# A change to a kernel

A Trainium2 kernel in raw Bass. Each change is traced through the code before it is run; then its result is given, and at the end why.

## The inputs

From the reference program:

~~~python
D_MODEL = 2048
BATCH = 1
SEQ = 128
DEPTH = 1
DEC_BATCH = 1
DEC_SEQ = 256
PAST_LEN = 128
GRID_W = 64
N_HEADS = 16
N_KV_HEADS = 4
HEAD_DIM = D_MODEL // N_HEADS
Q_WIDTH = N_HEADS * HEAD_DIM
KV_WIDTH = N_KV_HEADS * HEAD_DIM
HY_WIDTH = D_MODEL // 2
HY_SHORT_K = 3
HY_EMB_DIM = 33
HY_FILTER_HIDDEN = 64
HY_FAST_DECAY = 0.3
HY_SLOW_DECAY = 1.5
HY_DECAY_TARGET = 1e-2
N_BRANCH = 2
IN_WIDTH = Q_WIDTH + 2 * KV_WIDTH + 3 * HY_WIDTH + N_BRANCH * D_MODEL
N_EXPERTS = 16
EXPERT_FF = D_MODEL // 2
CAPACITY_FACTOR = 2
Q_BLOCK = 128
ROPE_THETA = 10000.0
NORM_EPS = 1e-6
kernel_name = 'hybrid_diffusion_attn_hyena_ec_step'
~~~

The reference program's inputs, by name, type and shape:

~~~text
x_prompt: float32 [1, 128, 2048]
x_sample: float32 [1, 256, 2048]
cache_k_ctx: float32 [1, 1, 128, 4, 128]
cache_v_ctx: float32 [1, 1, 128, 4, 128]
c: float32 [1, 2048]
c_ctx: float32 [2048]
w_ada: float32 [1, 2048, 12288]
b_ada: float32 [1, 12288]
g_pre_mix: float32 [1, 2048]
g_post_mix: float32 [1, 2048]
g_pre_ffn: float32 [1, 2048]
g_post_ffn: float32 [1, 2048]
w_in: float32 [1, 2048, 10240]
q_norm_g: float32 [1, 128]
k_norm_g: float32 [1, 128]
w_attn_o: float32 [1, 2048, 2048]
hy_conv_w: float32 [1, 3, 3072]
hy_conv_b: float32 [1, 3072]
hy_f1_w: float32 [1, 33, 64]
hy_f1_b: float32 [1, 64]
hy_sin_freq: float32 [1, 64]
hy_f2_w: float32 [1, 64, 64]
hy_f2_b: float32 [1, 64]
hy_f3_w: float32 [1, 64, 2048]
hy_skip: float32 [1, 1024]
w_hy_o: float32 [1, 1024, 2048]
w_out: float32 [1, 2048, 2048]
w_router: float32 [1, 2048, 16]
w_exp_gate: float32 [1, 16, 2048, 1024]
w_exp_up: float32 [1, 16, 2048, 1024]
w_exp_down: float32 [1, 16, 1024, 2048]
~~~

## The kernel

This version passes the check below. Parts that the changes do not touch are left out, as marked.

~~~python
from contextlib import ExitStack
import math
import numpy as np
import concourse.bass as bass
from concourse import mybir
F32 = mybir.dt.float32
ALU = mybir.AluOpType
ACT = mybir.ActivationFunctionType
AX_X = mybir.AxisListType.X
ds = bass.ds
P = 128
D = 2048
KT = D // P
NC_ = 512
HK = 8
# ... lines 16 to 18 left out
MT = T // P
# ... lines 20 to 24 left out
HYT = HYW // P
HYH = HYT // 2
PAIRS = range(2, 12)
PAST = 128
NE = 16
FF = D // 2
CAPC, CAPL = 2 * TC // NE, 2 * TL // NE
SLOTS = CAPC + CAPL
EPS = 1e-6
# ... lines 34 to 53 left out
def build(nc, x_prompt, x_sample, cache_k, cache_v, cols, w_ada, w_in_first, w_in, qk_g, w_attn_o, f1_w, f_vec, f2_w,
# ... lines 55 to 57 left out
    with ctx:
# ... lines 59 to 62 left out
        def view(t, off, *dims):
            n = int(np.prod(dims))
            v = t[:, off:off + n]
            if len(dims) == 1:
                return v
            names = "abcd"[:len(dims)]
            return v.rearrange(f"p ({' '.join(names)}) -> p {' '.join(names)}",
                               **{k: d for k, d in zip(names[1:], dims[1:])})
        ring_t = sb("ring", 4 * HK * NC_)
        RA, RB, RC = sb("RA", MT * D), sb("RB", MT * D), sb("RC", MT * D)
        RE, RF = sb("RE", 2 * MT * D), sb("RF", 3072)
        KC = sb("KC", N_COLS + N_TABS)
        MODS = sb("MODS", 192 + 64 + 64)
        SM = sb("SM", 184)
        GX = sb("GX", 2048 + 3840)
        RG, XX = GX[:, 0:2048], GX[:, 2048:5888]
# ... lines 79 to 81 left out
        pieces, pairs = view(ring_t, 0, 8, 2 * FF), view(ring_t, 0, 4, 4 * FF)
# ... lines 83 to 103 left out
        facc = view(RB, 0, MT, D)
# ... lines 105 to 113 left out
        ye = view(RC, 4096, 4, NC_)
# ... lines 115 to 157 left out
        gate_1, gate_row = view(SM, 136, 2, KT), view(RG, 1408, P)
# ... lines 159 to 164 left out
        x_cur = view(RF, 0, KT, SLOTS)
        s_cur = view(RF, 768, T)
        hTe = view(RF, 1152, HK, SLOTS)
        hTe_last = view(RF, 2048, HK, SLOTS)
# ... lines 169 to 175 left out
        cond = view(SM, 60, KT, 2)
# ... lines 177 to 187 left out
        act_s, h_s = view(RF, 1536, NC_), view(RG, 0, 2, NC_)
        ss, ss_out = view(SM, 0, 12), view(SM, 0, 16)
        neghalf = view(SM, 124, 12)
        rstd = view(SM, 24, 12)
        rstd3 = view(SM, 24, MT, 4)
        mx = view(SM, 36, 2, 3)
        nb = view(SM, 42, 2, 3)
        rs = view(SM, 48, 2, 3)
        ri = view(SM, 54, 2, 3)
        AT = (2, 0, 1)
        TILES = (1, 2, 0)
        BY_DVE = (6, 7)
        BY_ACT = [k for k in range(KT) if k not in BY_DVE]
# ... lines 201 to 206 stand in the diff
        HY_B, H0, H1, B_Q0, B_Q, B_S, B_P, B_O = ((4, 5), (2, 3)), (3, 5), (4, 2), 5, 6, (0, 1), (0, 1), 6
        B_T, B_TR1 = (0, 1, 6, 7), (4, 5, 7)
        B_DOWN = ((2, 3), (0, 1), (2, 3), (0, 1))
        A0, A1 = (3, 5), (4, 0)
        MODS_AT = 384
        gate_rows_in = nc.dram_tensor("gate_rows", (2 * KT, P), F32).ap()
        Q_B = (1, 2)
        SEVEN = range(3, 6)
        def bank(b, n=512, off=0, p0=0, p1=P):
            return PS[p0:p1, b, off:off + n]
        def sums_of(b, p0=0, p1=P):
            return bank(7, P, MODS_AT, p0, p1) if 16 <= b < 20 else bank(6, P, 64, p0, p1)
# ... lines 219 to 225 left out
        piece_used, gu_done, down_done = sem("piece_used"), sem("gu_done"), sem("down_done")
# ... lines 227 to 234 left out
        means, roots = sem("means"), sem("roots")
# ... lines 236 to 260 left out
        facc_zero, xe_st, sc_st, e_silu, e_h, e_htr, e_hT, e_yc, e_sc, e_acc = (
            sem(n) for n in ("facc_zero", "xe_st", "sc_st", "e_silu", "e_h", "e_htr", "e_hT", "e_yc", "e_sc",
                             "e_acc"))
        y_half = sem("y_half")
        sumsq4, diag2_ready, g2_bc, g2_used, y_ready = (
            sem(n) for n in ("sumsq4", "diag2_ready", "g2_bc", "g2_used", "y_ready"))
# ... lines 267 to 368 left out
        def _(sp):
# ... lines 370 to 485 left out
            def down_quarter(d, c, r):
                return w_down_last[d, c, r]
            def piece_free(e, q):
# ... lines 489 to 494 left out
                else:
                    sp.wait_ge(down_done, 2 * e + 2)
# ... lines 497 to 554 left out
            def expert(e):
                for q in range(0, PIECES, 2):
                    if q < 6:
                        sp.wait_ge(piece_used, e * RELEASES + (q - 5))
                    elif q == 6:
                        sp.wait_ge(down_done, e * 2)
# ... lines 561 to 565 left out
            def last_two():
                e = NE - 2
                base = e * RELEASES
                for q in range(0, 32, 2):
                    if q < 6:
                        sp.wait_ge(piece_used, base + (q - 5))
                    elif q == 6:
                        sp.wait_ge(down_done, 2 * e)
# ... lines 574 to 581 left out
                for q in range(32, 2 * PIECES):
                    if q < 38:
                        sp.wait_ge(piece_used, base + 14 + (q - q % 2 - 22))
                    elif q < 40:
                        sp.wait_ge(gu_done, 2 * e + 4)
                    elif q % 2 == 0:
# ... lines 588 to 594 stand in the diff
                    load_tile(N_WO + 2 * c + h, w_out, 2 * c + h)
                if c == 1:
                    sp.wait_ge(blocks_used, by_pe(N_WO - 2))
                    load_piece(0, 0, home_of(0, 0))
            first_expert()
            early_expert(1)
# ... lines 601 to 606 left out
            for m in range(MT):
                dst = y_prompt if m == 0 else y_sample[(m - 1) * P:m * P, :]
                for h in range(2):
                    hs = slice(h * (D // 2), (h + 1) * (D // 2))
# ... lines 611 to 614 left out
        def _(pe):
            mm, trp = nc.tensor.matmul, nc.tensor.transpose
            def ada(b, j):
                pe.wait_ge(landed[j], b * 16 + 16)
                for k in range(HK):
                    kk, g = j % 2 * HK + k, k % 4
                    last = mm(bank(5 if j // 2 else 7, p0=32 * g, p1=32 * g + 32), condS[:, kk, :],
                              ring[:, j, k, :], start=kk < 4, stop=kk >= KT - 4)
                last.then_inc(blocks_used, 1)
            def ada_quarter(t, j):
                pe.wait_ge(landed[j], t * 16 + 16)
                for k in range(4):
                    for half in range(2):
                        last = mm(bank(5 if half else 7, p0=32 * k, p1=32 * k + 32), condS[:, 4 * j + k, :],
                                  quarters[:, j, k, half * NC_:(half + 1) * NC_], start=j == 0, stop=j == 3)
                last.then_inc(blocks_used, 1)
            def ada_sums(b, acc=acc_c):
# ... lines 632 to 634 left out
                lo = 30 - 2 * (b - 8)
                for j in range(4):
                    last = mm(sums_of(b, 32 * j, 32 * j + 32), picks[:, lo:lo + 32], acc[0][:, paired(j)],
# ... lines 638 to 713 left out
            def latent_spectrum(n):
                taps, cs, hs = dec if n < 2 else hN, n // 2, slice(n % 2 * NC_, (n % 2 + 1) * NC_)
# ... lines 716 to 943 left out
            def qkv_units(i, j0, j1):
                n, w = qkv_at(i), IN_QKV + 2 * (i - 3)
                wa, wb = ring[:, n % 4], ring[:, (n + 1) % 4]
                lo, hi = slice(0, 2 * P), slice(2 * P, NC_)
# ... lines 948 to 1077 left out
            for t in range(KT):
# ... lines 1079 to 1100 left out
                elif t == 7:
                    pe.wait_ge(gate_cols, 1)
                    pe.wait_ge(sums_read, 9)
                    trp(bank(7, P, MODS_AT, p1=2 * KT), gate_1.rearrange("p c k -> p (c k)"), ident).then_inc(gate_turned, 1)
# ... lines 1105 to 1214 left out
            def out_units(q, j0, j1):
                n, (b0, b1) = N_WO + 2 * q, B_OUT[q]
                wa, wb = ring[:, n % 4], ring[:, (n + 1) % 4]
                lo, hi = slice(0, 2 * P), slice(2 * P, NC_)
# ... lines 1219 to 1340 left out
            def gather_rest(k):
                if k == 0:
                    pe.wait_ge(sel2_ready, 3)
                    pe.wait_ge(e_acc, 3 + 12)
                elif k == 8:
                    pe.wait_ge(e_acc, 3 + 24)
# ... lines 1347 to 1353 left out
            def scatter_matrix(p):
                pe.wait_ge(e_acc, p * 12 + 3)
# ... lines 1356 to 1359 left out
            def scatter(pair, i, m, t, halves=(0, 1)):
                if m == 0:
                    pe.wait_ge(e_yc, pair * 4 + (i + 3))
                for u in halves:
                    n = 2 * t + u
                    pe.wait_ge(e_acc, pair * 12 + n)
                    mm(bank(4 + n % 4), s_cur[0:64 + SLOTS, m * P:(m + 1) * P],
                       ye[0:64 + SLOTS, 2 * i + u, :], start=True, stop=True).then_inc(e_sc, 1)
            def expert(e, pair=None, turn=None, at=LISTED, rest=None, gates=False):
# ... lines 1369 to 1374 left out
                def landing(q):
                    if at >= 3 and q % 2:
                        return
                    home = home_of(at, q)
                    pe.wait_ge(piece_sem(home), (e - at) * 48 + (steps_of(home) * loads_of(at, q) + before_pieces(home)))
                if not first:
                    pe.wait_ge(xe_st, e)
                if pair is not None:
                    pe.wait_ge(sc_st, pair + 1)
                if gates:
                    pe.wait_ge(e_yc, 2 * e)
# ... lines 1386 to 1433 left out
                for k in range(HK):
                    landing(16 + k)
                    for i in range(2):
                        for u in range(2):
                            last = mm(bank(2 + i, p0=64 * u, p1=64 * u + SLOTS), hTe[:, k, :],
                                      part_of(home_of(at, 16 + k), (2 * i + u) * NC_),
                                      start=k == 0, stop=k == HK - 1)
                        if k == HK - 1:
                            last.then_inc(down_done, 1)
                    if k < HK - 1:
                        last.then_inc(piece_used, 1)
            expert(0, at=0)
            expert(1, at=1, turn=0)
            expert(2, at=2, pair=0)
            expert(3, at=3, turn=1, rest=0)
            expert(4, at=4, pair=1)
            expert(5, at=5, turn=2, rest=8)
            pe.wait_ge(gat2_a, KT)
            for p in range(3, NE // 2 - 2):
                expert(p * 2, at=min(p * 2, LISTED), pair=p - 1)
                expert(p * 2 + 1, at=min(p * 2 + 1, LISTED), turn=p)
            expert(NE - 4, pair=NE // 2 - 3)
            expert(NE - 3, turn=NE // 2 - 2, gates=True)
            def last_two():
                e, pair = NE - 2, NE // 2 - 1
                def landing(q):
                    if q % 2 == 0:
                        pe.wait_ge(piece_in[q % 8], (e - LISTED) * 48 + 16 * (loads_of(LISTED, q % 8) + q // 8))
                    elif q >= 32:
                        pe.wait_ge(piece_in[q % 8], 16 * (loads_of(LISTED, q % 8) + q // 8 - 4))
                def gate_up(d, beside):
                    pe.wait_ge(xe_st, e + d)
                    for i in range(KT // 2):
                        q = 16 * d + 2 * i
                        landing(q)
                        landing(q + 1)
                        for k in range(2):
                            kk = 2 * i + k
                            for n in range(2):
                                for u in range(2):
                                    last = mm(bank(n, p0=64 * u, p1=64 * u + SLOTS), x_cur[:, kk, :],
                                              pieces[:, (q + u) % 8, k * FF + n * NC_:k * FF + (n + 1) * NC_],
# ... lines 1476 to 1482 left out
                def hidden_columns(d, n, b):
                    pe.wait_ge(e_h, (e + d) * 2 + (n + 1))
                    for j in range(4):
                        o, src, i_ = bank(b + n, SLOTS, j * SLOTS), h_s[0:SLOTS, n, paired(j)], \
                            ident[0:SLOTS, 0:SLOTS]
                        last = mm(o, src, i_, start=True, stop=True) if j == 0 else trp(o, src, i_)
# ... lines 1489 to 1502 stand in the diff
                    for k in range(4):
                        for u in range(2):
                            last = mm(bank(B_DOWN[c][d], 2 * P, p0=64 * u, p1=64 * u + SLOTS),
                                      (hTe_last if d else hTe)[:, 4 * r + k, :],
                                      pieces[:, q % 8, k * NC_ + u * 2 * P:k * NC_ + (u + 1) * 2 * P],
                                      start=r == 0 and k == 0, stop=r == 1 and k == 3)
                    if r == 1:
                        last.then_inc(down_done, 1)
                    elif c < 2:
                        last.then_inc(piece_used, 1)
                pe.wait_ge(sc_st, pair)
                gate_up(0, lambda t: scatter(pair - 1, t // MT, t % MT, t))
                scatter(pair - 1, 1, 1, 4)
                hidden_columns(0, 0, 2)
                scatter(pair - 1, 1, 2, 5, (0,))
                hidden_columns(0, 1, 2)
                scatter(pair - 1, 1, 2, 5, (1,))
                gate_up(1, lambda t: scatter_matrix(pair) if t == 1 else None)
                pe.wait_ge(e_hT, 2 * e + 2)
                down_part(0, 0, 0)
                down_part(0, 0, 1)
                pe.wait_ge(sc_st, pair + 1)
                hidden_columns(1, 0, 4)
                hidden_columns(1, 1, 4)
# ... lines 1527 to 1533 stand in the diff
                        down_part(c, d, 0)
# ... lines 1535 to 1541 stand in the diff
            A = nc.scalar.activation
            act.dma_start(col, cols).then_inc(small_in, 16)
            act.dma_start(KC[:, N_COLS:N_COLS + N_TABS], tabs).then_inc(small_in, 16)
            def squares(m):
                A(sq_scr, xn[:, m, :], ACT.Square, accum_out=ss[:, m:m + 1]).then_inc(sumsq1, 1)
                act.drain()
            act.wait_ge(x_in, 16)
            squares(0)
            act.wait_ge(f_arg, 1)
            A(arg, arg, ACT.Sin).then_inc(f_sin, 1)
            for m in range(1, MT):
                act.wait_ge(xs_in[m - 1], 16)
                squares(m)
# ... lines 1555 to 1557 left out
            A(xn[:, 0, :], xn[:, 0, :], ACT.Copy, scale=rstd[:, 0:1]).then_inc(xn1_a, 1)
# ... lines 1559 to 1563 left out
            for k in range(1, KT, 2):
                act.wait_ge(tr1, k + 1)
                A(hT[:, k, :], bank(B_TR1[k % 3], T), ACT.Copy).then_inc(tr1_a, 1)
            act.dma_start(dft_t[:, 0:1280], dft[:, 0:1280]).then_inc(dft_in, 16)
            def rows(used, src_bank, dst):
                act.wait_ge(blocks_used, used)
                A(dst, bank(src_bank), ACT.Copy).then_inc(rows_copied, 1)
            def context_spectrum(cs):
                act.wait_ge(f_dft, 2 * cs + 1)
                A(spec[:, 0, cs, 0:NC_], bank(2 * cs), ACT.Copy).then_inc(f_spec_a, 1)
            def even_part(n):
                act.wait_ge(f_dft, 5 + n)
                A(spec[:, 1, n // 2, n % 2 * NC_:(n % 2 + 1) * NC_], bank(2 * (n % 2)), ACT.Copy).then_inc(f_spec_a, 1)
            def rows_together(i):
                act.wait_ge(cols_done, 2 * i + 1)
                A(both_rows, bank(6, P), ACT.Copy).then_inc(rows_copied, 1)
# ... lines 1580 to 1608 left out
            def read_units(which, p, j0, j1):
# ... lines 1610 to 1616 left out
                for j in range(j0, j1):
# ... lines 1618 to 1629 left out
                    else:
                        A(to[j], bank(b[j % 2], TH), ACT.Copy).then_inc(unit_read, 1)
# ... lines 1632 to 1642 left out
            def u_copy(n, b):
                half, m = n // MT, n % MT
                act.wait_ge(u_tr, n + 1)
                A(uN[:, m, half * NC_:(half + 1) * NC_], bank(b), ACT.Copy).then_inc(u_cp, 1)
            def evict(i, m):
# ... lines 1648 to 1651 left out
                if i < 2:
                    A((kN, vN)[i][:, m, :], bank(m), ACT.Copy).then_inc(qkv_raw, 1)
                else:
                    A(qN[i - 2][:, :, m, :], bank(m).rearrange("p (h d) -> p h d", h=4), ACT.Copy).then_inc(qkv_raw, 1)
            def context_rows(i):
                act.wait_ge(qkv_tile, 6 + i - 2)
                A(qN[i - 2][:, :, 0, :], bank(0).rearrange("p (h d) -> p h d", h=4), ACT.Copy).then_inc(qkv_raw, 1)
            def latent_rows(i, j0, j1):
                q, lo, hi = qN[i - 2], slice(0, 2), slice(2, 4)
                to = (q[:, lo, 1, :], spare_q[0], q[:, hi, 1, :], q[:, hi, 2, :], spare_q[1], spare_q[2], q[:, lo, 2, :])
                for j in range(j0, j1):
# ... lines 1663 to 1665 left out
                    A(to[j], bank(Q_B[j % 2], 2 * P).rearrange("p (h d) -> p h d", h=2), ACT.Copy).then_inc(unit_read, 1)
# ... lines 1667 to 1681 left out
            def query_copy(h):
                act.wait_ge(at_trq, h + 1)
                A(qT, bank(B_Q if h else B_Q0, T), ACT.Copy).then_inc(at_qT, 1)
            def key_copy(g, b):
                act.wait_ge(at_trk, g + 1)
                A(kT[:, g, :], bank(b), ACT.Copy).then_inc(at_kT, 1)
# ... lines 1688 to 1731 left out
            def exponentials(h):
                act.wait_ge(at_max, h + 1)
                for t, (lo, hi) in enumerate(((0, 384), (384, 768), (768, 896))):
                    src = (bank(B_S[0], 384), bank(B_S[1], 384), bank(B_S[0], TC, 384))[t]
                    A(prob[:, lo:hi], src, ACT.Exp, bias=nb[:, h % 2, t:t + 1], scale=SCALE,
                      accum_out=rs[:, h % 2, t:t + 1])
# ... lines 1738 to 1743 left out
            def head_out(h):
                act.wait_ge(at_o, h + 1)
                A(qN[h // 4][:, h % 4, :, :].rearrange("p m d -> p (m d)"), bank(B_O, T), ACT.Copy).then_inc(at_oc, 1)
# ... lines 1747 to 1750 left out
            for t in range(KT):
# ... lines 1752 to 1763 left out
                A(probT[:, 512:896], bank(B_P[1], 384), ACT.Copy).then_inc(at_pa, 1)
                if t < KT - 1:
                    query_copy(t + 1)
                if t == 8:
                    act.wait_ge(gate_turned, 2)
                    A(gate_row[0:2 * KT, :], bank(7, P, MODS_AT, p1=2 * KT), ACT.Copy).then_inc(gate_cols, 1)
# ... lines 1770 to 1784 left out
            def gate_quarters(p):
# ... lines 1786 to 1788 left out
                A(sig_a[0][:, 0:TH], bank(b0, TH), ACT.Copy).then_inc(g_copied, 1)
                act.wait_ge(g_unit, 6 * p + 3)
                A(sig_a[1][:, 0:TH], bank(b0, TH), ACT.Copy).then_inc(g_copied, 1)
                act.wait_ge(g_unit, 6 * p + 4)
                A(sig_a[1][:, TH:T], bank(b1, TH), ACT.Copy).then_inc(g_copied, 1)
# ... lines 1794 to 1799 left out
            def proj_quarters(p):
                n, b0, b1 = N_GA + 3 * p + 1, A1[0], A1[1]
                act.wait_ge(p_unit, 6 * p + 1)
                A(y_a[0][:, 0:TH], bank(b0, TH), ACT.Copy).then_inc(p_copied, 1)
                act.wait_ge(p_unit, 6 * p + 3)
                A(y_a[1][:, 0:TH], bank(b0, TH), ACT.Copy).then_inc(p_copied, 1)
                act.wait_ge(p_unit, 6 * p + 4)
                A(y_a[1][:, TH:T], bank(b1, TH), ACT.Copy).then_inc(p_copied, 1)
                act.wait_ge(blocks_used, by_pe(n))
                A(y_a[0][:, TH:T], bank(b0, TH), ACT.Copy).then_inc(p_copied, 1)
# ... lines 1810 to 1818 left out
            def row_squares(i):
                m = TILES[i]
                act.wait_ge(res_ready, 4 * i + 4)
                A(sq_scr, res[:, m, :], ACT.Square, accum_out=ss_r[:, m:m + 1]).then_inc(sumsq_r, 1)
                act.drain()
            def columns_copy(i, c0, c1):
                m = TILES[i]
                for c in range(c0, c1):
                    act.wait_ge(tr2, 4 * i + c + 1)
                    A(rT[:, 4 * c:4 * c + 4, m * P:(m + 1) * P] if m else rT_c[:, 4 * c:4 * c + 4, :], bank(B_T[c]).rearrange("p (k t) -> p k t", k=4),
                      ACT.Copy).then_inc(tr2_a, 1)
            def sum_squares(src, at):
                A(sq_scr[:, 0:src.shape[1]], src, ACT.Square, accum_out=ss_out[:, at:at + 1]).then_inc(sumsq3, 1)
# ... lines 1832 to 1835 left out
            def read_out(q):
                (b0, b1), c = B_OUT[q], q * NC_
                for j, (b, m, at) in ((0, (b0, 1, c)), (2, (b0, 1, c + 2 * P)), (3, (b1, 2, c + 2 * P))):
                    act.wait_ge(unit, unit_at("out", q, j))
                    A(mix[:, m, at:at + 2 * P], bank(b, 2 * P), ACT.Copy).then_inc(out_copied, 1)
# ... lines 1841 to 1861 left out
            A(lgr_l, bank(4, TL), ACT.Copy).then_inc(lg_cp, 1)
# ... lines 1863 to 1882 left out
            def scatter_matrix(p):
                act.wait_ge(sg_tr, p + 1)
                A(s_cur, bank(4, T), ACT.Copy).then_inc(sc_st, 1)
            def expert(e, odd, turn=None, rest=None, first=False):
# ... lines 1887 to 1889 left out
                for n in range(2):
# ... lines 1891 to 1893 left out
                    A(act_s[0:SLOTS, :], bank(n, p1=SLOTS), ACT.Silu).then_inc(e_silu, 1)
# ... lines 1895 to 1901 left out
                for i in range(2):
                    act.wait_ge(down_done, e * 2 + (i + 1))
                    for u in range(2):
                        last = A(ye[64 * odd:64 * odd + SLOTS, 2 * i + u, :],
                                 bank(2 + i, p0=64 * u, p1=64 * u + SLOTS), ACT.Copy)
                    last.then_inc(e_yc, 1)
            for k in BY_ACT:
# ... lines 1909 to 1911 left out
                elif k == 5:
                    row_squares(2)
                    act.wait_ge(lg_mm, MT)
                    A(lgr_c, bank(2, TC), ACT.Copy).then_inc(lg_cp, 1)
# ... lines 1916 to 1929 left out
            def last_two():
                e = NE - 2
                for d in range(2):
                    if d:
                        scatter_matrix(NE // 2 - 1)
                    for n in range(2):
                        act.wait_ge(gu_done, 2 * (e + d) + (n + 1))
                        if d or n:
                            act.wait_ge(e_h, 2 * (e + d) + n)
# ... lines 1939 to 1960 stand in the diff
            g_ = nc.gpsimd
            g_.memset(condS[:, :, :], 0.0).then_inc(cond_ready, 1)
            g_.memset(picks, 0.0)
            pool.drain()
            for c in range(2):
# ... lines 1966 to 1973 left out
            def inv_root(src_sem, n, cols_, done):
                pool.wait_ge(src_sem, n)
                g_.tensor_tensor(rstd[:, 0:cols_], ss[:, 0:cols_], neghalf[:, 0:cols_],
# ... lines 1977 to 1980 left out
            inv_root(means, 1, MT, roots)
            def head_roots(i):
                pool.wait_ge(means, i + (MEAN_QK + 1))
                g_.tensor_tensor(rstd, ss, neghalf, ALU.pow).then_inc(roots, 1)
# ... lines 1985 to 2005 left out
            def add_rows(i, c):
                at = {11: 1, 22: 4, 12: 5}[c]
                pool.wait_ge(unit_read, unit_at("qkv", i, at))
                d = qN[i - 2][:, slice(0, 2) if c == 11 else slice(2, 4), 2 if c == 22 else 1, :]
# ... lines 2010 to 2041 left out
            for i, m in enumerate(TILES):
                pool.wait_ge(means, MEAN_OUT[i] + 1)
                g_.tensor_tensor(rstd[:, m:m + 1], smx[:, m:m + 1], neghalf[:, m:m + 1], ALU.pow).then_inc(roots, 1)
                if i > 0:
                    pool.wait_ge(means, MEAN_ROUTER[i - 1] + 1)
# ... lines 2047 to 2059 left out
            g_.memset(ye[:, :, :], 0.0).then_inc(zeros, 1)
# ... lines 2061 to 2066 left out
            g_.memset(facc[:, :, :], 0.0).then_inc(facc_zero, 1)
# ... lines 2068 to 2085 left out
            for m in range(MT):
                pool.wait_ge(means, MEAN_Y + m + 1)
# ... lines 2088 to 2090 left out
        def _(dve):
            V = nc.vector
            ts_, tt, stt = V.tensor_scalar, V.tensor_tensor, V.scalar_tensor_tensor
            def mean_square(sem_in, n_in, cols_, width, done):
                dve.wait_ge(sem_in, n_in)
                ts_(ss[:, 0:cols_], ss[:, 0:cols_], 1.0 / width, EPS, ALU.mult, ALU.add).then_inc(done, 1)
            def sine_argument(src_bank, bias, n):
# ... lines 2098 to 2108 left out
                ts_(a, a, PI_IN, -PI_IN, ALU.min, ALU.max).then_inc(f_arg, 1)
# ... lines 2110 to 2114 left out
            for m in range(1, MT):
                ts_(xn[:, m, :], xn[:, m, :], rstd[:, m:m + 1], None, ALU.mult).then_inc(xn1, 1)
# ... lines 2117 to 2125 left out
            for k in range(0, KT, 2):
                dve.wait_ge(tr1, k + 1)
                V.tensor_copy(hT[:, k, :], bank(B_TR1[k % 3], T)).then_inc(tr1_v, 1)
            absorbed = [8]
            def absorb(n):
                for b in range(absorbed[0], n):
                    dve.wait_ge(cols_done, b + 1)
                    if b == 8:
                        V.tensor_copy(sums, sums_of(b)).then_inc(sums_read, 1)
# ... lines 2135 to 2148 left out
            def modulate_a(i):
                dve.wait_ge(cols_done, 2 * i + 2)
                for part in (SHIFT1, SCALE1):
                    lo = part * KT + 4 * i
# ... lines 2153 to 2167 left out
            for m in range(MT):
# ... lines 2169 to 2171 left out
                tt(hN[:, m, 0:HYW], hN[:, m, 0:HYW], hN[:, m, HYW:D], ALU.subtract).then_inc(f_sumdiff, 1)
            dve.wait_ge(tr1_a, KT // 2)
            def context_spectrum(cs):
                dve.wait_ge(f_dft, 2 * cs + 2)
                V.tensor_copy(spec[:, 0, cs, NC_:2 * NC_], bank(2 * cs + 1)).then_inc(f_spec_v, 1)
            def latent_spectrum(n):
                cs, hs = n // 2, slice(n % 2 * NC_, (n % 2 + 1) * NC_)
# ... lines 2179 to 2343 left out
            def key_squares():
# ... lines 2345 to 2351 left out
                ts_(ss, ss, 1.0 / HD, EPS, ALU.mult, ALU.add).then_inc(means, 1)
            def query_means(i):
                dve.wait_ge(sumsq1, MT + i)
                ts_(ss, ss, 1.0 / HD, EPS, ALU.mult, ALU.add).then_inc(means, 1)
# ... lines 2356 to 2375 left out
            def qk_ready():
                dve.drain()
                V.memset(SM[:, 121:122], 0.0).then_inc(qk_done, 1)
# ... lines 2379 to 2460 left out
            def maxima(h):
# ... lines 2462 to 2467 left out
                ts_(nb[:, p, :], mx[:, p, :], -SCALE, None, ALU.mult).then_inc(at_max, 1)
            def normalise(h):
                p = h % 2
                dve.wait_ge(at_exp, h + 1)
                V.reciprocal(ri[:, p, :], rs[:, p, :]).then_inc(at_norm, 1)
# ... lines 2473 to 2520 left out
            def proj_weights(p):
# ... lines 2522 to 2525 left out
                lo, hi = slice(0, HYH), slice(HYH, HYT)
# ... lines 2527 to 2530 left out
                tt(w[1], b[:, hi, c2], w[0], ALU.subtract).then_inc(unit_weights, 1)
# ... lines 2532 to 2728 left out
            def add_out(q, part):
                (b0, b1), c = B_OUT[q], q * NC_
                lo, hi = slice(c, c + 2 * P), slice(c + 2 * P, c + NC_)
# ... lines 2732 to 2751 left out
            V.memset(SM[:, 121:122], 0.0).then_inc(mod3_read, 1)
# ... lines 2753 to 2775 left out
            def gated_out(q, m):
                lo, hi = slice(q * NC_, q * NC_ + 2 * P), slice(q * NC_ + 2 * P, (q + 1) * NC_)
# ... lines 2778 to 2788 left out
                else:
                    dve.wait_ge(sumsq3, done + 3)
                    tt(natural(mix[:, 2, hi]), natural(mix[:, 2, hi]), turned(1, hi), ALU.mult).then_inc(wo_mul, 1)
                    dve.wait_ge(sumsq3, done + 4)
                    tt(natural(mix[:, 2, lo]), natural(bank(B_OUT[q][0], 2 * P)), turned(1, lo), ALU.mult).then_inc(wo_mul, 1)
# ... lines 2794 to 2815 left out
            for c in range(2):
                V.tensor_reduce(wr_sum[:, c * NE:(c + 1) * NE], wr_shift[:, c, :, :].rearrange("p k e -> p e k"),
                                AX_X, ALU.add).then_inc(wr_split, 1)
            def residual(i):
# ... lines 2820 to 2823 left out
                ts_(smx[:, m:m + 1], smx[:, m:m + 1], 0.25 / D, EPS, ALU.mult, ALU.add).then_inc(means, 1)
                dve.wait_ge(roots, MEAN_OUT[i] + 1)
                for c in range(4):
                    cs = slice(c * NC_, (c + 1) * NC_)
# ... lines 2828 to 2846 left out
            V.tensor_copy(b_row[:, :, :], bank(6, 2 * NE).rearrange("p (c e) -> p c e", c=2)).then_inc(b_copied, 1)
# ... lines 2848 to 2856 left out
            def router_mean(g):
                ms = slice(0, 1) if g else slice(1, MT)
                dve.wait_ge(sumsq_r, MT if g else 2)
                ts_(ss_r[:, ms], ss_r[:, ms], 1.0 / D, EPS, ALU.mult, ALU.add).then_inc(means, 1)
# ... lines 2861 to 2882 left out
            def chosen(g):
# ... lines 2884 to 2898 left out
                tiles = 1 if g else 2
# ... lines 2900 to 2911 left out
            def normalised_c(e0, e1, to_c, ready):
                ts_(to_c, selC[:, e0:e1, :].rearrange("p e s -> p (e s)"), rstd_r[:, 0:1], None, ALU.mult).then_inc(ready, 1)
# ... lines 2914 to 2949 left out
            def accumulate(pair, i, m, t):
                for u in range(2):
                    n = 2 * t + u
                    q = slice((2 * i + u) * NC_, (2 * i + u + 1) * NC_)
                    dve.wait_ge(e_sc, pair * 12 + (n + 1))
                    tt(facc[:, m, q], facc[:, m, q], bank(4 + n % 4), ALU.add).then_inc(e_acc, 1)
            def products(e, n):
                dve.wait_ge(e_silu, e * 2 + (n + 1))
                tt(h_s[0:SLOTS, n, :], act_s[0:SLOTS, :], bank(n, p0=64, p1=64 + SLOTS), ALU.mult).then_inc(e_h, 1)
            def products_to_columns(e, n):
                dve.wait_ge(e_htr, e * 2 + (n + 1))
                V.tensor_copy(hTe[:, 4 * n:4 * n + 4, :],
                              bank(2 + n, 4 * SLOTS).rearrange("p (k s) -> p k s", k=4)).then_inc(e_hT, 1)
            def gates(n):
                gate_rows(1, g2_rows, 2, diag2_ready, g2_bc, g2_used, n, n + 2)
            def expert(e, pair=None, with_gates=False):
                for t in range(4):
                    if pair is not None:
                        accumulate(pair, t // MT, t % MT, t)
# ... lines 2969 to 2976 left out
                if pair is not None:
                    accumulate(pair, 1, 1, 4)
                    accumulate(pair, 1, 2, 5)
            dve.wait_ge(gat_ca, len(BY_ACT) + KT)
            V.memset(SM[:, 121:122], 0.0).then_inc(e_acc, 3)
# ... lines 2982 to 2990 left out
            expert(2, pair=0)
            expert(3)
            with dve.Fori(2, NE // 2 - 2) as p:
                expert(p * 2, pair=p - 1)
                expert(p * 2 + 1)
            expert(NE - 4, pair=NE // 2 - 3)
            expert(NE - 3, with_gates=True)
            expert(NE - 2, pair=NE // 2 - 2)
            products(NE - 1, 0)
            products(NE - 1, 1)
            for n in range(2):
# ... lines 3002 to 3045 stand in the diff
    f32 = np.float32
    p = np.arange(P)
    tabs = np.zeros((P, N_TABS), f32)
    tabs[:, T_ID:T_ID + P] = np.eye(P)
    tabs[:, T_SEL2:T_SEL2 + 2] = (p[:, None] % 32) == np.arange(2)
# ... lines 3051 to 3062 left out
    def positions(L):
# ... lines 3064 to 3069 left out
        lo, hi = math.log(1e-2) / 1.5, math.log(1e-2) / 0.3
        deltas = np.abs(np.linspace(lo, hi, HYW, dtype=f32))
# ... lines 3072 to 3074 left out
    zfeat = np.ascontiguousarray(np.concatenate([zc, zl]).T)
    decay = np.concatenate([dc, dl]).reshape(MT, P, HYW)
# ... lines 3077 to 3079 left out
    ang = np.concatenate([(np.floor(n / 64))[:, None] * inv_freq[None], (n % 64)[:, None] * inv_freq[None]], 1)
    ang = ang.astype(f32).reshape(TL, 2, 1, half // 2)
    cos = np.broadcast_to(np.cos(ang), (TL, 2, 2, half // 2))
    sin = np.concatenate([np.sin(ang), -np.sin(ang)], axis=2)
    rope = np.stack([cos.reshape(TL, HD), sin.reshape(TL, HD)], 1).reshape(2, P, 2, HD)
    rope = np.ascontiguousarray(rope.transpose(1, 0, 2, 3)).astype(f32)
# ... lines 3086 to 3092 stand in the diff
    return np.stack([tiles_of(w, h * HK * P, HK * P, c * NC_, NC_) for c in blocks for h in range(2)])
def ada_tiles(w):
    pairs_ = [np.concatenate([w[:, c * NC_:(c + 1) * NC_] for c in (i, i + 4)], axis=1) for i in range(2)]
    quarters = [tiles_of(w_, j * NC_, NC_, 0, 2 * NC_) for w_ in pairs_ for j in range(4)]
    return np.concatenate([np.stack(quarters), half_tiles(w, (2, 6, 3, 7) + tuple(range(8, 24)))])
def in_tiles(w):
    pairs_ = [tiles_of(w, 0, D, 6 * NC_ + 2 * P * s, 2 * P) for s in PAIRS]
    gates = [tiles_of(w, 0, D, 12 * NC_ + 2 * P * s, 2 * P) for s in range(16)]
    return np.concatenate([half_tiles(w, range(6)), np.stack(pairs_ + gates)])
def kernel(**inputs):
# ... lines 3103 to 3105 left out
    def columns(v):
        return np.asarray(v).reshape(-1, P).T
    def pairs(v):
        return np.asarray(v).reshape(-1, P, 2).transpose(0, 2, 1).reshape(-1, P).T
    b_ada = a["b_ada"].reshape(-1)
    cols = np.ascontiguousarray(np.concatenate([
        columns(a["c_ctx"]), columns(a["c"]), columns(b_ada[:2 * D]), pairs(b_ada[2 * D:]), columns(a["g_pre_mix"]),
# ... lines 3113 to 3118 left out
    router[:, :, 0:NE] = a["w_router"][0].reshape(HK, P, 2, NE).transpose(1, 0, 2, 3).reshape(P, KT, NE)
    ins = [
        ("x_prompt", a["x_prompt"][0]), ("x_sample", a["x_sample"][0]),
        ("cache_k", a["cache_k_ctx"].reshape(PAST, KVW)), ("cache_v", a["cache_v_ctx"].reshape(PAST, KVW)),
        ("cols", cols), ("w_ada", ada_tiles(a["w_ada"][0])),
        ("w_in_first", tiles_of(a["w_in"][0], 0, D, 6 * NC_, NC_)), ("w_in", in_tiles(a["w_in"][0])),
        ("qk_g", np.concatenate([a["q_norm_g"], a["k_norm_g"]])), ("w_attn_o", np.stack([tiles_of(a["w_attn_o"][0], 0, D, 2 * P * i, 2 * P) for i in range(8)])),
# ... lines 3126 to 3129 left out
        ("w_gate_up", np.concatenate([a["w_exp_gate"].reshape(NE * HK * P, 2 * FF),
                                      a["w_exp_up"].reshape(NE * HK * P, 2 * FF)], axis=1)),
        ("w_down", a["w_exp_down"].reshape(NE * HYH * P, 2 * D)), ("w_down_last", quarter_tiles(a["w_exp_down"][0][NE - 2:])),
        ("tabs", tabs), ("dft", dft), ("zfeat", zfeat), ("decay", decay), ("rope", rope),
    ]
    outs = [("y_prompt", (TC, D)), ("y_sample", (TL, D)), ("state_k", (TC, KVW)), ("state_v", (TC, KVW))]
    nc = bacc.Bacc("TRN2", target_bir_lowering=False, num_devices=1, dynamic_dma_scratch_size=1024)
    arrays, args = {}, []
    for name, v in ins:
        arrays[f"in_{name}"] = np.ascontiguousarray(v)
# ... lines 3140 to 3144 left out
    return (r["out_y_prompt"].reshape(1, TC, D), r["out_y_sample"].reshape(1, TL, D),
            r["out_state_k"].reshape(1, 1, TC, NKV, HD), r["out_state_v"].reshape(1, 1, TC, NKV, HD))
~~~

## The check

Each version is built for the chip and then run in the instruction-level simulator with its race detector on. The run must end, and the outputs must be finite and agree with the reference within bounds. A version can fail by a data race, a semaphore race, a deadlock, NaN or inf, wrong values, a read of memory that it has not written, or a refusal by the build. The simulator fills memory that was never written with NaN and refuses most reads of bytes that still belong to an earlier tile.

## Change 1, to the kernel above

~~~diff
--- before.py
+++ after.py
@@ -201,6 +201,7 @@
         aff, vsel = view(SM, 56, 4, NE), view(SM, 136, MT, NE)
         smx = view(SM, 20, MT)
         m8 = view(SM, 12, 8)
+        ss_y, part_y = view(SM, 0, MT, 5), view(SM, 16, MT)
         rstd_r, ss_r = view(SM, 48, MT), view(SM, 51, MT)
         PS = ctx.enter_context(nc.psum_tensor("PS", [P, 8, 512], F32))
         B_OUT = ((4, 5), (4, 5), (0, 1), (4, 5))
@@ -588,7 +589,7 @@
                         sp.wait_ge(piece_used, base + 28 + ((q - 40) // 2 + 1))
                     else:
                         sp.wait_ge(down_done, 2 * e + ((q - 40) // 2 + 1))
-                    sp.dma_start(pieces[:, q % 8, :], down_quarter(q % 4 // 2, (q - 32) // 4, q % 2))\
+                    sp.dma_start(pieces[:, q % 8, :], down_quarter(*((q % 2, 3, q % 4 // 2) if q >= 44 else (q % 4 // 2, (q - 32) // 4, q % 2))))\
                         .then_inc(piece_in[q % 8], 16)
             for c in range(4):
                 for h in range(2):
@@ -1489,14 +1490,31 @@
                     last.then_inc(e_htr, 1)
                 def last_scatter(c):
                     pe.wait_ge(e_yc, 2 * e + 2 * (c + 1))
-                    if c == 3:
-                        pe.wait_ge(y_half, 1)
                     for m in range(MT):
                         n = MT * c + m
                         if n >= 4:
                             pe.wait_ge(e_acc, pair * 12 + 3 + (n - 3))
                         mm(bank(4 + n % 4), s_cur[0:64 + SLOTS, m * P:(m + 1) * P], ye[0:64 + SLOTS, c, :],
                            start=True, stop=True).then_inc(e_sc, 1)
+                def last_columns_scatter(w):
+                    pe.wait_ge(e_yc, 2 * e + 2 * (4 + w))
+                    if w == 1:
+                        pe.wait_ge(y_half, 1)
+                    for m in range(MT):
+                        n = (3 + w) * MT + m
+                        pe.wait_ge(e_acc, pair * 12 + 3 + (n - 3))
+                        mm(bank(4 + n % 4, 2 * P), s_cur[0:64 + SLOTS, m * P:(m + 1) * P],
+                           ye[0:64 + SLOTS, 3, w * 2 * P:(w + 1) * 2 * P], start=True, stop=True).then_inc(e_sc, 1)
+                def last_columns(w, d):
+                    q = 44 + 2 * w + d
+                    landing(q)
+                    for k in range(HK):
+                        for u in range(2):
+                            last = mm(bank(B_DOWN[3 - w][d], P, p0=64 * u, p1=64 * u + SLOTS),
+                                      (hTe_last if d else hTe)[:, k, :],
+                                      pieces[:, q % 8, k * 2 * P + u * P:k * 2 * P + (u + 1) * P],
+                                      start=k == 0, stop=k == HK - 1)
+                    last.then_inc(down_done, 1)
                 def down_part(c, d, r):
                     q = 32 + 4 * c + 2 * d + r
                     landing(q)
@@ -1527,7 +1545,7 @@
                 pe.wait_ge(e_hT, 2 * e + 4)
                 down_part(0, 1, 0)
                 down_part(0, 1, 1)
-                for c in range(1, 4):
+                for c in range(1, 3):
                     for d in range(2):
                         if c > 1:
                             pe.wait_ge(e_yc, 2 * e + 2 * (c - 2) + (d + 1))
@@ -1535,7 +1553,13 @@
                         if d == 0:
                             last_scatter(c - 1)
                         down_part(c, d, 1)
-                last_scatter(3)
+                for w in range(2):
+                    for d in range(2):
+                        pe.wait_ge(e_yc, 2 * e + 2 + 2 * w + (d + 1))
+                        last_columns(w, d)
+                        if d == 0:
+                            last_columns_scatter(0) if w else last_scatter(2)
+                last_columns_scatter(1)
             last_two()
         @blk.scalar
         def _(act):
@@ -1939,22 +1963,35 @@
                         A(act_s[0:SLOTS, :], bank(n, p1=SLOTS), ACT.Silu).then_inc(e_silu, 1)
                 def outputs(c, d):
                     act.wait_ge(down_done, 2 * e + 2 * c + (d + 1))
-                    for u in range(1 if c == 3 and d == 1 else 2):
+                    for u in range(2):
                         last = A(ye[64 * d:64 * d + SLOTS, c, u * 2 * P:(u + 1) * 2 * P],
                                  bank(B_DOWN[c][d], 2 * P, p0=64 * u, p1=64 * u + SLOTS), ACT.Copy)
                     last.then_inc(e_yc, 1)
-                def squares(c):
+                def last_outputs(w, d):
+                    act.wait_ge(down_done, 2 * e + 6 + 2 * w + (d + 1))
+                    for u in range(1 if w == 1 and d == 1 else 2):
+                        at = w * 2 * P + u * P
+                        last = A(ye[64 * d:64 * d + SLOTS, 3, at:at + P],
+                                 bank(B_DOWN[3 - w][d], P, p0=64 * u, p1=64 * u + SLOTS), ACT.Copy)
+                    last.then_inc(e_yc, 1)
+                def squares(n, lo, hi):
                     for m in range(MT):
-                        act.wait_ge(e_acc, 3 + 12 * (NE // 2 - 1) + MT * c + m + 1)
-                        A(act_s, facc[:, m, c * NC_:(c + 1) * NC_], ACT.Square,
-                          accum_out=ss[:, 4 * m + c:4 * m + c + 1]).then_inc(sumsq4, 1)
+                        act.wait_ge(e_acc, 3 + 12 * (NE // 2 - 1) + MT * n + m + 1)
+                        A(act_s[:, 0:hi - lo], facc[:, m, lo:hi], ACT.Square,
+                          accum_out=ss_y[:, m, n:n + 1]).then_inc(sumsq4, 1)
                         act.drain()
-                for c in range(4):
+                for c in range(3):
                     if c > 0:
-                        squares(c - 1)
+                        squares(c - 1, (c - 1) * NC_, c * NC_)
                     outputs(c, 0)
                     outputs(c, 1)
-                squares(3)
+                squares(2, 2 * NC_, 3 * NC_)
+                last_outputs(0, 0)
+                last_outputs(0, 1)
+                squares(3, 3 * NC_, 3 * NC_ + 2 * P)
+                last_outputs(1, 0)
+                last_outputs(1, 1)
+                squares(4, 3 * NC_ + 2 * P, D)
             last_two()
         @blk.gpsimd
         def _(pool):
@@ -3002,44 +3039,48 @@
                 dve.wait_ge(e_htr, 2 * NE - 2 + (n + 1))
                 V.tensor_copy(hTe_last[:, 4 * n:4 * n + 4, :],
                               bank(4 + n, 4 * SLOTS).rearrange("p (k s) -> p k s", k=4)).then_inc(e_hT, 1)
-            def last_sum(c, m):
-                n, cs = MT * c + m, slice(c * NC_, (c + 1) * NC_)
-                dve.wait_ge(e_sc, 12 * (NE // 2 - 1) + n + 1)
-                tt(facc[:, m, cs], facc[:, m, cs], bank(4 + n % 4), ALU.add).then_inc(e_acc, 1)
-            def last_gate(c, m):
-                cs = slice(c * NC_, (c + 1) * NC_)
+            last_columns = [slice(0, NC_), slice(NC_, 2 * NC_), slice(2 * NC_, 3 * NC_), slice(3 * NC_, 3 * NC_ + 2 * P),
+                            slice(3 * NC_ + 2 * P, D)]
+            def last_sum(n, m):
+                cs = last_columns[n]
+                dve.wait_ge(e_sc, 12 * (NE // 2 - 1) + MT * n + m + 1)
+                tt(facc[:, m, cs], facc[:, m, cs], bank(4 + (MT * n + m) % 4, cs.stop - cs.start), ALU.add)\
+                    .then_inc(e_acc, 1)
+            def last_gate(n, m):
+                cs = last_columns[n]
                 tt(f_g[:, m, cs], facc[:, m, cs], g2_rows[:, min(m, 1), cs], ALU.mult)
             def mean_root(m):
-                dve.wait_ge(sumsq4, 3 * MT + m + 1)
-                V.tensor_reduce(smx[:, m:m + 1], ss[:, 4 * m:4 * m + 4], AX_X, ALU.add)
-                dve.drain()
-                ts_(smx[:, m:m + 1], smx[:, m:m + 1], 1.0 / D, EPS, ALU.mult, ALU.add).then_inc(means, 1)
+                dve.wait_ge(sumsq4, 4 * MT + m + 1)
+                ts_(smx[:, m:m + 1], ss_y[:, m, 4:5], 1.0 / D, part_y[:, m:m + 1], ALU.mult, ALU.add).then_inc(means, 1)
             def finish(m, h):
                 hs = slice(h * (D // 2), (h + 1) * (D // 2))
                 if h == 0:
                     dve.wait_ge(roots, MEAN_Y + m + 1)
                 stt(out=res[:, m, hs], in0=f_g[:, m, hs], scalar=rstd[:, m:m + 1], in1=res[:, m, hs],
                     op0=ALU.mult, op1=ALU.add).then_inc(y_ready, 1)
-            for c in range(3):
+            for n in range(4):
                 for m in range(MT):
-                    last_sum(c, m)
+                    last_sum(n, m)
                     dve.drain()
-                    last_gate(c, m)
-            dve.wait_ge(down_done, 2 * NE + 4)
-            V.tensor_copy(ye[64:64 + SLOTS, 3, 2 * P:NC_], bank(B_DOWN[3][1], 2 * P, p0=64, p1=64 + SLOTS))\
-                .then_inc(y_half, 1)
-            last_sum(3, 0)
-            last_sum(3, 1)
+                    last_gate(n, m)
+            dve.wait_ge(sumsq4, 4 * MT)
+            V.tensor_reduce(part_y, ss_y[:, :, 0:4], AX_X, ALU.add)
+            dve.drain()
+            ts_(part_y, part_y, 1.0 / D, EPS, ALU.mult, ALU.add)
+            dve.wait_ge(down_done, 2 * NE + 6)
+            V.tensor_copy(ye[64:64 + SLOTS, 3, 3 * P:NC_], bank(B_DOWN[2][1], P, p0=64, p1=64 + SLOTS)).then_inc(y_half, 1)
+            last_sum(4, 0)
+            last_sum(4, 1)
             mean_root(0)
-            last_sum(3, 2)
+            last_sum(4, 2)
             mean_root(1)
-            last_gate(3, 0)
+            last_gate(4, 0)
             finish(0, 0)
             mean_root(2)
             finish(0, 1)
             for m in range(1, MT):
                 finish(m, 0)
-                last_gate(3, m)
+                last_gate(4, m)
                 dve.drain()
                 finish(m, 1)
 def tables():
@@ -3086,7 +3127,9 @@
     return tabs, dft_all, zfeat, decay, rope
 def quarter_tiles(w):
     w = w.reshape(2, 2, 2, P, 2, 4, NC_)
-    return np.ascontiguousarray(w.transpose(0, 5, 1, 3, 2, 4, 6)).reshape(2, 4, 2, P, 4 * NC_)
+    tiles = np.ascontiguousarray(w.transpose(0, 5, 1, 3, 2, 4, 6)).reshape(2, 4, 2, P, 4 * NC_)
+    tiles[:, 3] = w[..., 3, :].reshape(2, 2, 2, P, 2, 2, 2 * P).transpose(0, 5, 3, 1, 2, 4, 6).reshape(2, 2, P, 4 * NC_)
+    return tiles
 def tiles_of(w, row, rows, column, columns):
     return w[row:row + rows, column:column + columns].reshape(rows // P, P, columns).transpose(1, 0, 2).reshape(P, -1)
 def half_tiles(w, blocks):
~~~

### Trace

1. Hunks in diff order.
 - SM views: `ss_y` covers columns 0..14 and `part_y` 16..18, beside `smx` 20..22 and `rstd` 24..35.
 - SP: tiles q = 44..47 become (d, 3, w).
 - PE: block c = 3 splits into two 256-column halves through `last_columns` and `last_columns_scatter`. It uses banks 0..3 and 4..7, and `down_done`, `e_yc`, `e_acc`, `e_sc`, `y_half`.
 - ACT: `last_outputs`, and `squares` over five column groups; `sumsq4` now reaches 15.
 - DVE: five column groups, `part_y` computed early, `mean_root` shortened from reduce, drain and scale to one instruction.
 - Host: `quarter_tiles` repacks c = 3.

2. Does the host layout match the PE indexing? The row index splits as (a, b, p, g), and the old transpose makes k = 2b+g within r = a. The new one is `transpose(0, 5, 3, 1, 2, 4, 6)`, giving d, w, p, a, b, g, n. So k = 4a+2b+g, matching `hTe[:, k, :]` for k = 0..7. Each k takes 256 columns, split by u into 128, and 8*256 = 2048 fills a piece. SP at q = 44, 45 gives (0,3,0), (1,3,0), and q = 46, 47 gives w = 1. PE uses `q = 44 + 2 * w + d`, the same order. Data and shape agree.

3. Are ring slots freed in time? Slots for q = 44..47 held q = 36..39. The unchanged waits are `piece_used` base+28+3 for q = 44, `down_done` 2e+3 for 45, base+28+4 for 46, and 2e+4 for 47. The readers of q = 36..39 are the c = 1 `down_part` calls, which still increment so (`elif c < 2` for r = 0). Load counts per slot are unchanged, so `landing` holds.

4. Counts with e = 14 (2e = 28). `down_done`: c = 0..2 give 29..34, w = 0 gives 35, 36, and w = 1 gives 37, 38. `last_outputs` waits on 28+6+2w+d+1 = 35..38. DVE waits on `2 * NE + 6` = 38. `e_yc` follows the same values. `last_columns(0, d)` waits for 31+d, the evacuation of c = 1 from banks 0, 1. `last_columns(1, d)` waits for 33+d, the evacuation of c = 2 from banks 2, 3. The bank reuse is closed.

5. Scatter numbering: groups n = 0..4 give indices 0..14. Each index n ≥ 4 waits on `pair * 12 + 3 + (n - 3)`, which is the sum of index n-4, the previous user of bank 4+n%4. Index 12 waits until sum 8 has read bank 4; index 14 waits for sum 10. DVE reads `bank(4 + (MT * n + m) % 4, ...)` after `e_sc` 84+index+1. Widths 512 and 256 match both sides.

6. Could the new order deadlock? ACT `squares(2)` needs `last_scatter(2)`, which PE issues after `last_columns(0, 0)` and which needs `e_yc` 34 from `outputs(2, 1)`, earlier on ACT. `squares(3)` needs `last_columns_scatter(0)`, fed by `last_outputs(0, 1)`, also earlier. The w = 1 scatter needs `y_half`. DVE raises it after `sumsq4` 12 and `down_done` 38, neither of which depends on that scatter. The chain ends.

7. Do ACT and DVE collide in PSUM at the end? For w = 1, d = 1 ACT reads bank 3 partitions 0..47 and DVE reads bank 3 partitions 64..111. The Trainium skill's PSUM page says different quadrants of one bank may be accessed at once. The destinations, `ye` columns 256..383 and 384..511, are disjoint. DVE has one PSUM input here, so the operands are legal. The two PE start groups per bank also lie in separate quadrants.

8. SM: `ss_y[:, m, n]` is written by each Square before its `sumsq4` increment. The reduction of columns 0:4 waits for 12, and `mean_root(m)` waits for 13, 14, 15. `1.0 / D` then `part_y` as a [P, 1] scalar gives sum/D + EPS. Values are right.

9. Removing the reduction also removed its `dve.drain()` from `mean_root`, which ran three times. Which same-engine reads depended on those drains? The Trainium skill's VectorE page states that the pipeline flush does not make a same-engine read-after-write safe. It measured staleness between consecutive ops, and reports that a semaphore or one intervening op removes it.
 - `last_sum(4, 0)` to `last_gate(4, 0)`: the sum raises `e_acc`, ACT's Square waits for it and raises `sumsq4` 13, and `mean_root(0)` waits for 13. Ordered. m = 1 and 2 go through 14 and 15.
 - `part_y`, written by the undrained `ts_(part_y, ...)`: the following copy raises `y_half`, PE waits for it and raises `e_sc`, and `last_sum(4, 0)` waits for that. Given in-order retirement on DVE, this is ordered before `mean_root(0)`; the unseen detector may ask for more.

10. Next, the tail for m = 0: `last_gate(4, 0)`, `finish(0, 0)`, `mean_root(2)`, `finish(0, 1)`. `last_gate(4, 0)` writes `f_g[:, 0, 1792:2048]` with no increment. `finish(0, 1)` reads `f_g[:, 0, 1024:2048]`. What orders them? `finish(0, 0)` waits on `roots` from `mean_root(0)`, earlier than the gate. `mean_root(2)` waits on `sumsq4` 15, raised for `last_sum(4, 2)`, also earlier than the gate. `finish(0, 1)` waits on nothing, since `if h == 0` guards its only wait. Previously `mean_root(2)` contained the drain between write and read; now no drain or semaphore stands there.

11. The same pair for m = 1, 2 reads `last_gate(4, m)`, `dve.drain()`, `finish(m, 1)`, so the drain is kept there. Only m = 0 lost it. Two ops intervene, so stale data on silicon is unlikely by the measurement in step 9. A detector that orders by semaphores and drains still sees an unordered write and read of 256 columns.

12. The groups n ≤ 3 of `f_g` lie before the drain that follows `V.tensor_reduce(part_y, ...)`, so every other read in `finish` is covered.

13. Weighing: layout, counts, banks and progress hold. The one open place is `f_g[:, 0, 1792:2048]` between `last_gate(4, 0)` and `finish(0, 1)`, present on every schedule. The forecast is a data race on VectorE. The remaining doubt is whether the detector accepts two intervening ops as order.

Verdict before the run: it fails with a data race (chance of passing: 24 in 100).

### Result

The version failed with a data race.

~~~text
RaceCondition: Single-core race (core 0)
READ(RE) without proper synchronization with prior op WRITE(RE) which is DVE instruction #1694, but this READ is only synchronized with DVE instructions through #1692.
Prior Instruction I-13002 : DVE TensorTensor out=[dt.float32@RE_set+6016:[[12288, 128], [1, 256]]] in=[dt.float32@RB_set+1792:[[6144, 128], [1, 256]], dt.float32@RE_set+1792:[[12288, 128], [1, 256]]] op=AluOpType.mult 
Current Instruction I-13007 : DVE TensorScalarPtr out=[dt.float32@RA_set+1024:[[6144, 128], [1, 1024]]] in=[dt.float32@RE_set+5248:[[12288, 128], [1, 1024]], dt.float32@SM_set+24:[[184, 128], [1, 1]], dt.float32@RA_set+1024:[[6144, 128], [1, 1024]]] op0=AluOpType.mult reverse0=False op1=AluOpType.add reverse1=False apply_transpose=False is_tensor_scalar_addr=False is_scalar_tensor_tensor=True is_tensor_tensor_scan=False negate_second_output=False  update:S[y_ready]++1
~~~

## Trying a fix

Step 10 found this fault. Prior write #1694 at `RE_set+6016` is `last_gate(4, 0)`, and the read of 1024 columns at `RE_set+5248` is `finish(0, 1)`; coverage ends at #1692. The repair must supply a drain after that gate; only m = 0 lacks one.

~~~diff
--- before.py
+++ after.py
@@ -3078,4 +3078,5 @@
             finish(0, 0)
             mean_root(2)
+            dve.drain()
             finish(0, 1)
             for m in range(1, MT):
~~~

The drain stands after `last_gate(4, 0)` and before `finish(0, 1)`, so all 1024 columns of `f_g` are complete at the read. It changes no count and cannot block, because everything before it has its inputs already. For m = 1 and 2 the drain is present. The remaining risk is a fault behind this one, in the repacked columns or the final stores; steps 2 to 5 speak against wrong values. Chance of passing: 92 in 100.

The patched version passed the check.

The run confirms that a drain between `last_gate(4, 0)` and `finish(0, 1)` ends the race and that nothing behind it fails; the patched version was not run on a chip. The patch cures the fault. It gives up any overlap of `mean_root(2)` with `finish(0, 1)`, and keeps the rest of the change. A drain directly after `last_gate(4, 0)` would order the same pair. The try's "must supply a drain" is too strict: a semaphore raised by the gate and waited for before `finish(0, 1)` would order it too.

## Why change 1 failed

Deciding rule, from the message: a DVE read needs synchronisation with an earlier DVE write, and queue order does not count. Before the change, the `dve.drain()` between the reduce and the scale of `mean_root(2)` supplied it.

On a chip probably only the checker objects: the VectorE page of the Trainium skill measured that one intervening DVE op removes the stale read, and two stand here. That is a measurement, not a guarantee; this pair was not run on a chip.

The trace in hindsight. The forecast was right, and by the real cause; step 10 decided it. Recounting gives the same 15 `sumsq4`, 38 `down_done`, bank and slot values, and the 48 slots keep step 7's reads in separate quadrants.

Step 9's closing of `part_y` leaned on an assumed "in-order retirement on DVE". The result settles that doubt for the checker: `mean_root(0)` is earlier in the DVE stream and was not reported, and the patched version passed with that path unchanged. Step 13's doubt, whether two intervening ops count as order, is settled too: they do not for the checker. Step 3's "Load counts per slot are unchanged" follows from the diff, which alters only the source of these loads and leaves `landing` and the unprinted `loads_of` as they were. The patched version's pass shows no second fault behind the first.

To carry over. When a change shortens a helper that contained a VectorE `drain`, list every write before each call and every read after it on that engine, not only the helper's own operands, and find for each such read-after-write pair a drain that remains between them, or a semaphore that is raised by the write or by a later compute instruction of that engine and waited for before the read, directly or through a chain of other engines' waits as in step 9.
